# A change to a kernel

A Trainium2 kernel in raw Bass. Each change is traced through the code before it is run; then its result is given, and at the end why.

## The inputs

From the reference program:

~~~python
D_MODEL = 2048
BATCH = 1
SEQ = 256
DEPTH = 2
N_MIXERS = 2
BLOCK = 128
A_HEADS = 32
A_KV_HEADS = 4
A_HEAD_DIM = 64
A_GROUP = A_HEADS // A_KV_HEADS
WINDOW = 128
A_QKV_DIM = (A_HEADS + 2 * A_KV_HEADS) * A_HEAD_DIM
B_HEADS = 16
B_HEAD_DIM = 64
B_V_DIM = 2 * B_HEAD_DIM
B_QKV_DIM = B_HEADS * (2 * B_HEAD_DIM + 2 * B_HEAD_DIM + B_V_DIM)
P_HEADS = 8
N_KEYS = 128
N_EXPERTS = N_KEYS * N_KEYS
P_TOPK = 16
P_KEY_DIM = 256
P_HALF = P_KEY_DIM // 2
P_CHUNK = 128
LN_EPS = 1e-5
NEG = -1e30
ALPHA = (2.0 * DEPTH) ** 0.25
BETA = (8.0 * DEPTH) ** -0.25
N_A_LAYERS = (DEPTH + 1) // 2
N_B_LAYERS = DEPTH // 2
kernel_name = "hybrid_swa_sink_diffattn_peer_deepnorm"
_drawn_inputs = setup_inputs
def setup_inputs(seed: int = 0) -> dict:
    key = jax.random.key(seed)
    ks = jax.random.split(key, 20)
    f32 = jnp.float32
    D = D_MODEL
    nrm = lambda k, shape, scale: jax.random.normal(k, shape, f32) * scale
    return {
        'x': nrm(ks[0], (BATCH, SEQ, D), 1.0),
        'a_w_qkv': nrm(ks[1], (N_A_LAYERS, D, A_QKV_DIM), D ** -0.5),
        'a_sinks': nrm(ks[2], (N_A_LAYERS, A_HEADS), 0.5),
        'a_w_o': nrm(ks[3], (N_A_LAYERS, A_HEADS * A_HEAD_DIM, D), BETA * (A_HEADS * A_HEAD_DIM) ** -0.5),
        'b_w_qkv': nrm(ks[4], (N_B_LAYERS, D, B_QKV_DIM), D ** -0.5),
        'b_lambda_q1': nrm(ks[5], (N_B_LAYERS, B_HEAD_DIM), 0.1),
        'b_lambda_k1': nrm(ks[6], (N_B_LAYERS, B_HEAD_DIM), 0.1),
        'b_lambda_q2': nrm(ks[7], (N_B_LAYERS, B_HEAD_DIM), 0.1),
        'b_lambda_k2': nrm(ks[8], (N_B_LAYERS, B_HEAD_DIM), 0.1),
        'b_subln_g': 1.0 + nrm(ks[9], (N_B_LAYERS, B_V_DIM), 0.02),
        'b_w_o': nrm(ks[10], (N_B_LAYERS, B_HEADS * B_V_DIM, D), BETA * (B_HEADS * B_V_DIM) ** -0.5),
        'ln1_g': 1.0 + nrm(ks[11], (DEPTH, D), 0.02),
        'ln1_b': nrm(ks[12], (DEPTH, D), 0.02),
        'ln2_g': 1.0 + nrm(ks[13], (DEPTH, D), 0.02),
        'ln2_b': nrm(ks[14], (DEPTH, D), 0.02),
        'peer_w_q': nrm(ks[15], (DEPTH, D, P_HEADS * P_KEY_DIM), D ** -0.5),
        'peer_subkeys': nrm(ks[16], (DEPTH, P_HEADS, 2, N_KEYS, P_HALF), P_HALF ** -0.5),
        'peer_u': nrm(ks[17], (DEPTH, N_EXPERTS, D), D ** -0.5),
        'peer_v': nrm(ks[18], (DEPTH, N_EXPERTS, D), BETA * P_HEADS ** -0.5),
    }
def setup_inputs(seed=0):
    import zlib
    import numpy as np
    out = dict(_drawn_inputs(seed))
    spreads = {}
    factors = {'a_sinks': 3.848,
     'b_lambda_q1': 8.0,
     'b_lambda_q2': 3.446,
     'b_lambda_k2': 4.894,
     'b_subln_g': 7.927}
    for name, (base, spread) in spreads.items():
        noise = np.random.default_rng([zlib.crc32(name.encode()), seed]).standard_normal(out[name].shape)
        drawn = base * np.exp(spread * noise) if base else spread * noise
        out[name] = __import__('jax').numpy.asarray(drawn.astype(out[name].dtype))
    for name, factor in factors.items():
        out[name] = (out[name] * factor).astype(out[name].dtype)
    return out
~~~

## The kernel

This version passes the check below. Parts that the changes do not touch are left out, as marked.

~~~python
import math
from contextlib import ExitStack
import numpy as np
import concourse.bass as bass
from concourse import mybir
ALU = mybir.AluOpType
ACT = mybir.ActivationFunctionType
F32 = mybir.dt.float32
F32R = mybir.dt.float32r
U32 = mybir.dt.uint32
AX_X = mybir.AxisListType.X
P = 128
LN_EPS = 1e-5
# ... lines 14 to 19 stand in the diff
                  b_subln_g, b_w_o, ln1_g, ln1_b, ln2_g, ln2_b, peer_w_q, peer_subkeys, peer_u, peer_v, out):
    _, SEQ, D = x.shape
    DEPTH = ln1_g.shape[0]
    A_HEADS = a_sinks.shape[1]
    HD = b_lambda_q1.shape[1]
# ... lines 25 to 27 left out
    PH, NKEYS, PHALF = peer_subkeys.shape[1], peer_subkeys.shape[3], peer_subkeys.shape[4]
    HC = 2 * PH
    TOPK = 16
    PICKS = PH * TOPK
    T = SEQ // P
    KT = D // P
    ALPHA = (2.0 * DEPTH) ** 0.25
    SCALE = HD ** -0.5
    GROUP = 512
# ... lines 37 to 40 left out
    POOL_FROM = 1344
    assert T == 2 and D == 2048 and HD == 64 and PICKS == P and NKEYS == P and PHALF == P and DEPTH == 2
# ... lines 43 to 45 left out
    def stream(l):
        if l == 0:
            cols = [A_HEADS * HD] + [g * GROUP for g in range(4)]
        else:
            cols = [c * D + h * GROUP for h in range(4) for c in range(3)]
        out = [("qkv", col, q, g) for g, col in enumerate(cols) for q in range(CH)]
        n = len(cols)
        out += [("wo", g * GROUP, q, n + g) for g, q in LATE_PAIR]
        out += [("wq", g * GROUP, q, n + 4 + g) for g in range(4) for q in range(CH)]
        return out
    STREAM = [stream(l) for l in range(DEPTH)]
    C0 = [0, len(STREAM[0])]
# ... lines 58 to 64 stand in the diff
        return max(i for i, c in enumerate(STREAM[l]) if c[3] == g)
    def group_done(l, g):
        return C0[l] + last_chunk(l, g) + 1
    def dve_lows(c):
        return sum(STREAM[l][i][0] != "wq" for l in range(DEPTH) for i in range(len(STREAM[l])) if C0[l] + i < c)
# ... lines 70 to 81 left out
        last = 12 * 4 + 6
# ... lines 83 to 87 left out
    with ExitStack() as ctx:
        def sem(name):
            return ctx.enter_context(nc.semaphore(name))
        base = -(-nc.sbuf_base // 64) * 64
        top_of = [0]
        def at(name, offset, shape, dt=F32):
            size = int(np.prod(shape[1:])) * 4
            top_of[0] = max(top_of[0], offset + size)
            return nc.alloc_sbuf_tensor_at(name, shape, dt, offset=base + offset)
        K = 1024
        xt = at("xt", 0, [P, T, D])
# ... lines 99 to 102 left out
        xT_lo = at("xT_lo", 80 * K, [P, KT, T * P], F32R)
        oT_hi = at("oT_hi", 96 * K, [P, KT, T * P], F32R)
        oT_lo = at("oT_lo", 112 * K, [P, KT, T * P], F32R)
        qT = at("qT", 128 * K, [P, 2, BPG, T * P])
        kT = at("kT", 136 * K, [P, 2, BPG, T * P])
        vn = at("vn", 144 * K, [P, 2, T, GROUP])
        prob = at("prob", 152 * K, [P, 3, 4, 2 * P])
        pT = at("pT", 164 * K, [P, 2, 2, GROUP])
        orow = at("orow", 172 * K, [P, 2, GROUP])
        osq = at("osq", 176 * K, [P, GROUP])
        gb1 = at("gb1", 178 * K, [P, 2, D])
        skn = at("skn", 128 * K, [P, HC, PHALF])
        ring = at("ring", 96 * K, [P, RING, D])
        skT = at("skT", 160 * K, [P, HC, NKEYS])
        pqT = at("pqT", 168 * K, [P, 2, BPG, T * P])
# ... lines 118 to 124 stand in the diff
            small_at[0] += -(-int(np.prod(shape[1:])) * 4 // 32) * 32
            return t
# ... lines 127 to 132 stand in the diff
        sm = small("sm", [P, 8])
        mx = small("mx", [P, 2, 4])
        nm = small("nm", [P, 2, 4])
        rs = small("rs", [P, 2, 4])
        sk = small("sk", [P, 2, 4])
        rd = small("rd", [P, 2, 4])
        sq = small("sq", [P, 3, 4])
        stats = small("stats", [P, T, 4, 6])
        mv = small("mv", [P, T, 4])
        top = small("top", [P, 4, TOPK])
        topi = small("topi", [P, 4, TOPK], U32)
        topf = small("topf", [P, 4, TOPK])
        best = small("best", [P, 2, TOPK])
        pos = small("pos", [P, 3, 2 * TOPK], U32)
        posf = small("posf", [P, 2, 2 * TOPK])
        key = small("key", [P, 2, 2 * TOPK])
        gsum = small("gsum", [P, 2, PH])
        idx = small("idx", [P, T, PICKS], U32)
        idxs = small("idxs", [P, 2, RING], U32)
        gate = small("gate", [P, T, PICKS])
# ... lines 153 to 155 left out
        ps = ctx.enter_context(nc.psum_tensor("ps", [P, 8, 512], F32))
        x_in = [sem(f"x_in{t}") for t in range(T)]
        small_in = sem("small_in")
        gb_in = sem("gb_in")
# ... lines 160 to 165 left out
        rows_in = [sem(f"rows_in{r}") for r in range(RING)]
        slot_free = sem("slot_free")
        idx_staged = sem("idx_staged")
        gathers_begun = sem("gathers_begun")
        out_done = sem("out_done")
        const_pool = sem("const_pool")
        xT_done = sem("xT_done")
        xT_top = sem("xT_top")
# ... lines 174 to 195 left out
        ln_scaled = sem("ln_scaled")
        ln_done = sem("ln_done")
        ln_pool = sem("ln_pool")
        pool_step = sem("pool_step")
        skT_done = sem("skT_done")
        skT_moved = sem("skT_moved")
        rt_done = sem("rt_done")
        rt_moved = sem("rt_moved")
# ... lines 204 to 231 stand in the diff
                    if c >= 2:
                        sp.wait_ge(hi_done, c - 1)
                        sp.wait_ge(lo_pool, c - 1)
                        if dve_lows(c - 1) > dve_lows(c - 2):
                            sp.wait_ge(lo_dve, dve_lows(c - 1))
                    src = W[name, l].rearrange("(q k p) n -> q p k n", p=P, k=KK)[q][:, :, col:col + GROUP]
                    sp.dma_start(raw[:, c % 2], src).then_inc(w_in[c % 2], 16)
# ... lines 239 to 250 stand in the diff
            sp.wait_ge(out_done, 16 * T)
        @block.gpsimd
        def _(pool):
            pool.memset(ident[:], 0.0).then_inc(const_pool, 1)
            for m in range(2):
                pool.iota(mask[:, m, :], [[1, 2 * P]], base=-P, channel_multiplier=-1,
# ... lines 257 to 269 stand in the diff
            def low_part(l, i):
                c = C0[l] + i
                share = KK if STREAM[l][i][0] == "wq" else POOL_KK
                pool.wait_ge(hi_done, c + 1)
                if c >= 2:
                    pool.wait_ge(w_used, c - 1)
                r = c % 2
# ... lines 277 to 307 stand in the diff
                        for t in range(T):
                            norm_share(2 * T * l + t, t, gb1)
                    if i == WQ_SLOT[l] + 7:
# ... lines 311 to 327 stand in the diff
            a.dma_start(sink8[:], a_sinks[0:1, :].broadcast_to([P, A_HEADS])).then_inc(small_in, 16)
            for j, v in enumerate((b_lambda_q1, b_lambda_k1, b_lambda_q2, b_lambda_k2)):
                a.dma_start(lamv[:, j, :], v[0:1, :].broadcast_to([P, HD])).then_inc(small_in, 16)
            a.dma_start(subg[:], b_subln_g[0:1, :].broadcast_to([P, VD])).then_inc(small_in, 16)
            def high_part(c):
# ... lines 333 to 335 left out
                a.copy(w_hi[:, c % 2], raw[:, c % 2]).then_inc(hi_done, 1)
            def top_xT(n):
                for t in range(T):
                    for b in range(4):
                        a.wait_ge(xT_done, (n * T + t) * 4 + b + 1)
                        a.copy(xT_hi[:, 4 * b:4 * b + 4, t * P:(t + 1) * P],
                               ps[:, 4 * (1 - t) + b, :].rearrange("p (k n) -> p k n", n=P)).then_inc(xT_top, 1)
            def root(n):
                a.wait_ge(ln_var, n + 1)
                a.activation(mv[:, n % T, 2:3], mv[:, n % T, 1:2], ACT.Sqrt).then_inc(ln_root, 1)
            def move_group(l, g):
                if QKV[l] <= g < QKV[l] + 4:
                    return
                G = G0[l] + g
                lo = 2 * (G % 2)
                a.wait_ge(w_used, group_done(l, g))
                if g >= QKV[l] + 4:
                    j = g - QKV[l] - 4
                    if j >= 2:
                        a.wait_ge(rt_done, len(UNITS) * l + T * (j - 1))
                    dst = pqT[:, j % 2]
                elif l == 0 and g == 0:
                    a.copy(kT[:, 1, 0:2, :], ps[:, 0, :].rearrange("p (k n) -> p k n", n=T * P))
                    a.copy(vn[:, 0, :, 0:A_KV * HD], ps[:, 1, :].rearrange("p (t n) -> p t n", t=T)
# ... lines 360 to 366 left out
                elif l == 0:
                    if g - 1 >= 2:
                        a.wait_ge(sc_done, 4 * (g - 2))
                    dst = qT[:, (g - 1) % 2]
                else:
# ... lines 372 to 379 left out
                    dst = (qT if g % 3 == 0 else kT)[:, h % 2]
# ... lines 381 to 393 left out
            def move_turned(l, s, b):
# ... lines 395 to 399 left out
                if l == 0:
                    a.copy(pT[:, s % 2, b, :], ps[:, 6, :]).then_inc(pt_moved, 1)
                else:
                    a.copy(pT[:, s % 2, 0, 0:2 * P * (t + 1)], ps[:, 6, 0:2 * P * (t + 1)]).then_inc(pt_moved, 1)
            def unit(u):
                h, t = u // T, u % T
                a.wait_ge(ot_done, u + 1)
                a.copy(oT_hi[:, 4 * h:4 * h + 4, t * P:(t + 1) * P], ps[:, 7, :].rearrange("p (k n) -> p k n", n=P)
# ... lines 408 to 411 left out
            def route_scores(l, j):
                for t in range(T):
                    a.wait_ge(rt_done, len(UNITS) * l + T * j + t + 1)
# ... lines 415 to 420 stand in the diff
                    a.wait_ge(lam_dot, 2)
                    a.activation(sm[:, 2:4], sm[:, 0:2], ACT.Exp).then_inc(lam_exp, 1)
                top_xT(2 * l)
                for i in range(len(STREAM[l])):
                    if i == WQ_SLOT[l]:
                        for b in range(4):
                            a.wait_ge(skT_done, l * 4 + b + 1)
                            a.copy(skT[:, 4 * b:4 * b + 4, :], ps[:, 4 + b, :].rearrange("p (k n) -> p k n", n=P)
# ... lines 429 to 437 left out
                    if s3 is not None and l == 0:
                        t, hg = place(l, s3)
                        a.wait_ge(pv_done, s3 + 1)
                        a.copy(oT_hi[:, 2 * hg:2 * hg + 2, t * P:(t + 1) * P],
                               ps[:, 7, 0:2 * P].rearrange("p (j q) -> p j q", q=P)).then_inc(pv_top, 1)
# ... lines 443 to 455 left out
                    move_group(l, g)
                route_scores(l, PH // 2 - 1)
                for t in range(T):
# ... lines 459 to 466 stand in the diff
                    root(2 * T * l + T + t)
        @block.tensor
        def _(pe):
            def transpose_x(n):
# ... lines 471 to 477 stand in the diff
                        b = 4 * (1 - t) + k // 4
                        last = pe.transpose(ps[:, b, (k % 4) * P:(k % 4 + 1) * P], xt[:, t, k * P:(k + 1) * P],
                                            ident[:])
                        if k % 4 == 3:
                            last.then_inc(xT_done, 1)
                pe.wait_ge(xT_top, (n + 1) * 4 * T)
                pe.wait_ge(xT_rest, (n + 1) * 4 * T)
            def subkeys(l):
                pe.wait_ge(sk_in, 16 * (l + 1))
                for k in range(HC):
                    last = pe.transpose(ps[:, 4 + k // 4, (k % 4) * P:(k % 4 + 1) * P], skn[:, k, :], ident[:])
# ... lines 489 to 491 left out
            def product(out_ap, stationary, moving, start, stop):
                (s_hi, s_lo), (m_hi, m_lo) = stationary, moving
                pe.matmul(out_ap, s_hi, m_hi, start=start, stop=False, skip_group_check=True)
                pe.matmul(out_ap, s_hi, m_lo, start=False, stop=False, skip_group_check=True)
                return pe.matmul(out_ap, s_lo, m_hi, start=False, stop=stop, skip_group_check=True)
            def half_chunk(l, i, half):
# ... lines 498 to 509 left out
                lo = 2 * (G % 2)
                for kk in range(2 * half, 2 * half + 2):
# ... lines 512 to 516 left out
                    def cols(c0, n):
# ... lines 518 to 533 left out
            def scores(l, s):
# ... lines 535 to 537 left out
                buf = (s // 4) % 2
# ... lines 539 to 543 left out
                for m in range(4):
                    half = slice(HD * (m % 2), HD * (m % 2) + HD)
# ... lines 546 to 587 left out
            def unit(u):
# ... lines 589 to 592 left out
                for k in range(4):
                    last = pe.transpose(ps[:, 7, k * P:(k + 1) * P], orow[:, u % 2, k * P:(k + 1) * P], ident[:])
                last.then_inc(ot_done, 1)
            def route_products(l, j):
                pe.wait_ge(proj_free, G0[l] + QKV[l] + 4 + j + 1)
                if j >= 2:
                    pe.wait_ge(rt_moved, len(UNITS) * l + T * (j - 1))
                for t in range(T):
                    for b in range(BPG):
                        last = pe.matmul(ps[:, 4 + 2 * (j % 2) + t, b * P:(b + 1) * P],
# ... lines 603 to 608 stand in the diff
                    if i == WQ_SLOT[l]:
                        subkeys(l)
                        transpose_x(2 * l + 1)
# ... lines 612 to 627 left out
                        scores(l, s0)
                    j = i - WQ_SLOT[l]
                    if j > 0 and j % CH == 0:
# ... lines 631 to 636 stand in the diff
            def step(ins):
                ins.then_inc(dve_step, 1)
# ... lines 639 to 644 stand in the diff
                    return
                c = C0[l] + i
                v.wait_ge(hi_done, c + 1)
                if c >= 2:
                    v.wait_ge(w_used, c - 1)
                v.tensor_tensor(w_lo[:, c % 2, POOL_KK:KK, :], raw[:, c % 2, POOL_KK:KK, :],
                                w_hi[:, c % 2, POOL_KK:KK, :].bitcast(F32), ALU.subtract).then_inc(lo_dve, 1)
            def rest_xT(n):
                for t in range(T):
                    for b in range(4):
                        v.wait_ge(xT_top, (n * T + t) * 4 + b + 1)
                        at_ = (slice(None), slice(4 * b, 4 * b + 4), slice(t * P, (t + 1) * P))
                        v.tensor_tensor(xT_lo[at_], ps[:, 4 * (1 - t) + b, :].rearrange("p (k n) -> p k n", n=P),
                                        xT_hi[at_].bitcast(F32), ALU.subtract).then_inc(xT_rest, 1)
            def layer_norm(n, t, gb):
                step(v.bn_aggr(mv[:, t, 0:2], stats[:, t].rearrange("p a b -> p (a b)")))
                v.tensor_scalar(mv[:, t, 1:2], mv[:, t, 1:2], LN_EPS, None, ALU.add).then_inc(ln_var, 1)
# ... lines 662 to 674 stand in the diff
                G, c0 = G0[l] + g, (g - QKV[l]) * GROUP
                v.wait_ge(w_used, group_done(l, g))
                for t in range(T):
                    xs = xt[:, t, c0:c0 + GROUP]
                    last = v.scalar_tensor_tensor(out=xs, in0=xs, scalar=ALPHA, in1=ps[:, 2 * (G % 2) + t, :],
                                                  op0=ALU.mult, op1=ALU.add)
                last.then_inc(proj_free, 1)
                v.wait_ge(proj_free, G + 1)
                for t in range(T):
                    last = v.bn_stats(stats[:, t, g - QKV[l], :], xt[:, t, c0:c0 + GROUP])
                step(last)
            def bias(l, s):
# ... lines 687 to 700 left out
                if l == 0:
# ... lines 702 to 705 left out
                    v.tensor_scalar(sk_s, sk_s, SCALE, None, ALU.mult).then_inc(sc_ready, 1)
                else:
                    v.tensor_scalar(nm_s, mx_s, -SCALE, None, ALU.mult).then_inc(sc_ready, 1)
# ... lines 709 to 728 left out
            def move(l, s):
                t, hg = place(l, s)
                if l == 0:
                    v.wait_ge(pv_top, s + 1)
                    at_ = (slice(None), slice(2 * hg, 2 * hg + 2), slice(t * P, (t + 1) * P))
                    v.tensor_tensor(oT_lo[at_], ps[:, 7, 0:2 * P].rearrange("p (j q) -> p j q", q=P),
                                    oT_hi[at_].bitcast(F32), ALU.subtract).then_inc(pv_moved, 1)
# ... lines 736 to 742 left out
            def sub_norm(l, u):
# ... lines 744 to 749 left out
                v.tensor_scalar(sq[:, 0, :], sq[:, 0, :], 1.0 / VD, LN_EPS, ALU.mult, ALU.add).then_inc(sub_sq, 1)
# ... lines 751 to 754 left out
                v.tensor_tensor(o3, o3, subg[:].unsqueeze(1).broadcast_to([P, 4, VD]), ALU.mult).then_inc(sub_done, 1)
            def unit_rest(u):
                h, t = u // T, u % T
                v.wait_ge(ot_top, u + 1)
                at_ = (slice(None), slice(4 * h, 4 * h + 4), slice(t * P, (t + 1) * P))
                v.tensor_tensor(oT_lo[at_], ps[:, 7, :].rearrange("p (k n) -> p k n", n=P),
                                oT_hi[at_].bitcast(F32), ALU.subtract).then_inc(ot_rest, 1)
# ... lines 762 to 774 left out
            def route(l, j, t):
                v.wait_ge(rt_moved, len(UNITS) * l + T * j + t + 1)
# ... lines 777 to 783 left out
                at_ = slice(2 * TOPK * j, 2 * TOPK * (j + 1))
                v.tensor_tensor(gate[:, t, at_].rearrange("p (h k) -> p h k", h=2), best[:],
                                best[:, :, 0:1].broadcast_to([P, 2, TOPK]), ALU.subtract).then_inc(gate_sub, 1)
                v.tensor_scalar(pos[:, 1, :], pos[:, 0, :], 4, None, ALU.logical_shift_right)
                step(v.tensor_scalar(pos[:, 2, :], pos[:, 0, :], TOPK - 1, None, ALU.bitwise_and))
                step(v.tensor_copy(posf[:], pos[:, 1:3, :]))
                step(v.tensor_tensor(hot[:], posf[:].unsqueeze(3).broadcast_to([P, 2, 2 * TOPK, TOPK]),
                                     iota16[:].unsqueeze(1).unsqueeze(1).broadcast_to([P, 2, 2 * TOPK, TOPK]),
                                     ALU.is_equal))
                keys = topf[:].rearrange("p (h c) k -> p h c k", c=2)
                for c in range(2):
                    h4 = hot[:, c].rearrange("p (h n) k -> p h n k", h=2)
                    last = v.tensor_tensor(h4, h4, keys[:, :, c, :].unsqueeze(2).broadcast_to([P, 2, TOPK, TOPK]),
                                           ALU.mult)
                step(last)
                step(v.tensor_reduce(key[:], hot[:], AX_X, ALU.add))
                if l:
                    step(v.tensor_scalar(key[:, 1, :], key[:, 1, :], float(l * NKEYS * NKEYS), None, ALU.add))
                ins = v.scalar_tensor_tensor(out=idx[:, t, at_], in0=key[:, 0, :], scalar=float(NKEYS),
                                             in1=key[:, 1, :], op0=ALU.mult, op1=ALU.add)
# ... lines 804 to 840 stand in the diff
            step(v.tensor_scalar(sink8[:], sink8[:], 1.0 / SCALE, None, ALU.mult))
# ... lines 842 to 848 stand in the diff
                    step(v.tensor_tensor(sm[:, 4:5], sm[:, 3:4], sm[:, 2:3], ALU.subtract))
                    step(v.tensor_scalar(sm[:, 5:6], sm[:, 4:5], -(0.8 - 0.6 * math.exp(-0.3 * l)), None, ALU.add))
                rest_xT(2 * l)
                low_part(l, 0)
                for i in range(WQ_SLOT[l]):
# ... lines 854 to 856 left out
                    low_part(l, i + 1)
# ... lines 858 to 867 left out
                        bias(l, s0)
                residual(l, QKV[l] + 3)
# ... lines 870 to 898 stand in the diff
def kernel(**inputs):
    import numpy as _np
# ... lines 901 to 915 left out
~~~

## The check

Each version is built for the chip and then run in the instruction-level simulator with its race detector on. The run must end, and the outputs must be finite and agree with the reference within bounds. A version can fail by a data race, a semaphore race, a deadlock, NaN or inf, wrong values, a read of memory that it has not written, or a refusal by the build. The simulator fills memory that was never written with NaN and refuses most reads of bytes that still belong to an earlier tile.

## Change 1, to the kernel above

~~~diff
--- before.py
+++ after.py
@@ -14,6 +14,7 @@
 MASKED = -1e32
 LOWEST = -3.0e38
 RING = 8
+VRING = 4
 def alibi(n):
     return [float(s) for s in (2.0 ** (-8.0 * np.arange(1, n + 1) / n)).astype(np.float32)]
 def decoder_trunk(nc, x, a_w_qkv, a_sinks, a_w_o, b_w_qkv, b_lambda_q1, b_lambda_k1, b_lambda_q2, b_lambda_k2,
@@ -58,7 +59,13 @@
     G0 = [0, len(STREAM[0]) // CH]
     NCHUNKS = sum(len(s) for s in STREAM)
     QKV = [5, 12]
-    JOBS = 2 * T * PICKS
+    JOBS = T * PICKS
+    BATCHES = JOBS // RING
+    TB = BATCHES // T
+    VG = D // 2
+    VB = (D - VG) // P
+    SPREAD = 8
+    assert P // SPREAD == TB
     STEPS = 16
     WQ_SLOT = [CH * (QKV[l] + 4) for l in range(DEPTH)]
     def last_chunk(l, g):
@@ -118,7 +125,14 @@
         sc = at("sc", 176 * K, [P, 2, T, 4 * NKEYS])
         cand = at("cand", 184 * K, [P, T, 2, TOPK * TOPK])
         hot = at("hot", 188 * K, [P, 2, 2 * TOPK, TOPK])
-        gb2 = at("gb2", 176 * K, [P, 2, D])
+        spread = at("spread", 16 * K, [P, T, NKEYS, P])
+        onehot = at("onehot", 160 * K, [P, 2, 2, SPREAD, P])
+        vring = at("vring", 176 * K, [P, VRING, VG])
+        vblk = at("vblk", 144 * K, [P, VRING, D - VG])
+        pick = at("pick", 192 * K, [P, 2, PICKS], U32)
+        pickf = at("pickf", 193 * K, [P, 2, PICKS])
+        gb2 = at("gb2", 160 * K, [P, 2, D])
+        vout = at("vout", 64 * K, [P, VB, T * P])
         small_at = [194 * K]
         def small(name, shape, dt=F32):
             t = at(name, small_at[0], shape, dt)
@@ -127,6 +141,8 @@
         ident = small("ident", [P, P])
         mask = small("mask", [P, 2, 2 * P])
         iota16 = small("iota16", [P, TOPK])
+        iota_keys = small("iota_keys", [P, NKEYS])
+        pickT = small("pickT", [P, 3, P])
         sink8 = small("sink8", [P, A_HEADS])
         lamv = small("lamv", [P, 4, HD])
         subg = small("subg", [P, VD])
@@ -204,28 +220,41 @@
         gate_sub = sem("gate_sub")
         gate_exp = sem("gate_exp")
         routed = sem("routed")
+        vrows_in = [sem(f"vrows_in{r}") for r in range(VRING)]
+        vslot_free = sem("vslot_free")
+        vblk_in = [sem(f"vblk_in{r}") for r in range(VRING)]
+        vblk_used = sem("vblk_used")
+        picks_ready = sem("picks_ready")
+        pickT_done = sem("pickT_done")
+        pickT_moved = sem("pickT_moved")
+        onehot_ready = sem("onehot_ready")
+        spread_done = sem("spread_done")
+        spread_moved = sem("spread_moved")
+        gathered = sem("gathered")
+        vout_moved = sem("vout_moved")
+        vout_turned = sem("vout_turned")
         dots_kept = sem("dots_kept")
         gelu_done = sem("gelu_done")
         dve_step = sem("dve_step")
         W = {("qkv", 0): a_w_qkv[0], ("qkv", 1): b_w_qkv[0], ("wo", 0): a_w_o[0], ("wo", 1): b_w_o[0]}
         W.update({("wq", l): peer_w_q[l] for l in range(DEPTH)})
-        SHARED = [n for n in range(2 * T * DEPTH) if n % 4 != 2]
-        def shared_before(n):
-            return sum(m < n for m in SHARED)
         def ln_finished(eng, n):
             eng.wait_ge(ln_done, n + 1)
-            if n in SHARED:
-                eng.wait_ge(ln_pool, shared_before(n) + 1)
+            eng.wait_ge(ln_pool, n + 1)
         UNITS = [(j, t) for j in range(PH // 2) for t in range(T)]
+        DOTS = [(j, t) for t in range(T) for j in range(PH // 2)]
         UB = 2 * TOPK // RING
+        def gain_shift(eng, dst, g, b, l):
+            for j, v in enumerate((g, b)):
+                eng.dma_start(dst[:, j, :], v[l:l + 1, :].broadcast_to([P, D])).then_inc(gb_in, 16)
+        def vsum(t):
+            lo = 6 - 2 * t
+            return ps[:, lo:lo + 2, :].rearrange("p b n -> p (b n)")
         block = ctx.enter_context(nc.Block())
         @block.sync
         def _(sp):
             for t in range(T):
                 sp.dma_start(xt[:, t, :], x[0, t * P:(t + 1) * P, :]).then_inc(x_in[t], 16)
-            def gain_shift(dst, g, b, l):
-                for j, v in enumerate((g, b)):
-                    sp.dma_start(dst[:, j, :], v[l:l + 1, :].broadcast_to([P, D])).then_inc(gb_in, 16)
             for l in range(DEPTH):
                 for i, (name, col, q, _g) in enumerate(STREAM[l]):
                     c = C0[l] + i
@@ -239,12 +268,18 @@
                     if i == 8:
                         if l:
                             ln_finished(sp, 2 * T * l - 1)
-                        gain_shift(gb1, ln1_g, ln1_b, l)
+                        gain_shift(sp, gb1, ln1_g, ln1_b, l)
                     if i == WQ_SLOT[l] - 7:
                         sp.wait_ge(pv_moved, STEPS * (l + 1))
                         sp.dma_start(skn[:], peer_subkeys[l].rearrange("h c k d -> k (h c) d")).then_inc(sk_in, 16)
-                sp.wait_ge(routed, len(UNITS) * (l + 1))
-                gain_shift(gb2, ln2_g, ln2_b, l)
+                sp.wait_ge(slot_free, RING + JOBS * (l + 1))
+                experts = peer_v.rearrange("l e d -> (l e) d")
+                with sp.Fori(0, NKEYS // VRING) as it:
+                    for r in range(VRING):
+                        sp.wait_ge(vblk_used, it * VRING + l * NKEYS + r + 1)
+                        sp.dma_start(vblk[:, r, :], experts[bass.ds(it * (VRING * P) + (l * NKEYS + r) * P, P), VG:D]
+                                     ).then_inc(vblk_in[r], 16)
+                sp.wait_ge(vblk_used, NKEYS * (l + 1) + VRING)
             for t in range(T):
                 ln_finished(sp, 2 * T * (DEPTH - 1) + T + t)
                 sp.dma_start(out[0, t * P:(t + 1) * P, :], xt[:, t, :]).then_inc(out_done, 16)
@@ -257,13 +292,15 @@
                           allow_small_or_imprecise_dtypes=True).then_inc(const_pool, 1)
             pool.iota(iota16[:], [[1, TOPK]], base=0, channel_multiplier=0,
                       allow_small_or_imprecise_dtypes=True).then_inc(const_pool, 1)
-            pool.wait_ge(const_pool, 4)
+            pool.iota(iota_keys[:], [[1, NKEYS]], base=0, channel_multiplier=0,
+                      allow_small_or_imprecise_dtypes=True).then_inc(const_pool, 1)
+            pool.wait_ge(const_pool, 5)
             pool.affine_select(out=ident[:], in_=ident[:], compare_op=ALU.not_equal, fill=1.0, base=0,
                                pattern=[[-1, P]], channel_multiplier=1).then_inc(const_pool, 1)
             for m in range(2):
                 pool.affine_select(out=mask[:, m, :], in_=mask[:, m, :], compare_op=ALU.is_ge, fill=MASKED, base=P,
                                    pattern=[[-1, 2 * P]], channel_multiplier=1).then_inc(const_pool, 1)
-            pool.wait_ge(const_pool, 7)
+            pool.wait_ge(const_pool, 8)
             pool.affine_select(out=mask[:, 0, :], in_=mask[:, 0, :], compare_op=ALU.is_ge, fill=MASKED, base=-1,
                                pattern=[[1, 2 * P]], channel_multiplier=-1).then_inc(const_pool, 1)
             steps = [0]
@@ -277,31 +314,46 @@
                 pool.tensor_tensor(w_lo[:, r, 0:share, :], raw[:, r, 0:share, :],
                                    w_hi[:, r, 0:share, :].bitcast(F32), ALU.subtract).then_inc(lo_pool, 1)
             def norm_share(n, t, gb):
-                pool.wait_ge(ln_scaled, shared_before(n) + 1)
+                pool.wait_ge(ln_scaled, n + 1)
                 pool.wait_ge(gb_in, 32 * (n // T + 1))
                 xs = xt[:, t, POOL_FROM:D]
                 pool.tensor_tensor(xs, xs, gb[:, 0, POOL_FROM:D], ALU.mult).then_inc(pool_step, 1)
                 steps[0] += 1
                 pool.wait_ge(pool_step, steps[0])
                 pool.tensor_tensor(xs, xs, gb[:, 1, POOL_FROM:D], ALU.add).then_inc(ln_pool, 1)
-            def gather_batch(table, t, col, batch, half, it=0, stride=0):
+            def gather_u(t, col, batch, half, it=0, stride=0):
                 pool.tensor_copy(idxs[:, half, :], idx[:, t, bass.ds(it * (stride * RING) + col, RING)]
                                  ).then_inc(idx_staged, 1)
-                pool.wait_ge(idx_staged, it * stride + batch + 1)
+                pool.wait_ge(idx_staged, it * stride + batch // BATCHES * BATCHES + batch + 1)
                 for r in range(RING):
                     pool.wait_ge(slot_free, it * (stride * RING) + batch * RING + r + 1)
                     pool.sem_inc(gathers_begun, 1)
                     pool.indirect_dma_start(
-                        out=ring[:, r, :], out_offset=None, in_=table.rearrange("l e d -> (l e) d"),
+                        out=ring[:, r, :], out_offset=None, in_=peer_u.rearrange("l e d -> (l e) d"),
                         in_offset=bass.IndirectOffsetOnAxis(ap=idxs[:, half, r:r + 1], axis=0),
                     ).then_inc(rows_in[r], 16)
+            def gather_v(l, t, half, it):
+                picks = idx[:, t, bass.ds(it * (2 * RING) + half * RING, RING)]
+                pool.tensor_tensor(idxs[:, half, :], picks, picks, ALU.add).then_inc(idx_staged, 1)
+                pool.wait_ge(idx_staged, it * 2 + (2 * l + 1) * BATCHES + t * TB + half + 1)
+                for r in range(RING):
+                    pool.wait_ge(vslot_free, it * (2 * RING) + l * JOBS + t * PICKS + half * RING + r + 1)
+                    pool.sem_inc(gathers_begun, 1)
+                    pool.indirect_dma_start(
+                        out=vring[:, r % VRING, :], out_offset=None,
+                        in_=peer_v.rearrange("l e (h d) -> (l e h) d", d=VG),
+                        in_offset=bass.IndirectOffsetOnAxis(ap=idxs[:, half, r:r + 1], axis=0),
+                    ).then_inc(vrows_in[r % VRING], 16)
             for l in range(DEPTH):
-                b0 = l * JOBS // RING
+                b0 = l * BATCHES
+                def unit_routed(n):
+                    j, t = DOTS[n]
+                    pool.wait_ge(routed, len(UNITS) * l + UNITS.index((j, t)) + 1)
                 def early(b):
-                    j, t = UNITS[b // UB]
+                    j, t = DOTS[b // UB]
                     if b % UB == 0:
-                        pool.wait_ge(routed, len(UNITS) * l + b // UB + 1)
-                    gather_batch(peer_u, t, 2 * TOPK * j + (b % UB) * RING, b0 + b, b % 2)
+                        unit_routed(b // UB)
+                    gather_u(t, 2 * TOPK * j + (b % UB) * RING, b0 + b, b % 2)
                 for i in range(1 if l else 0, len(STREAM[l])):
                     low_part(l, i)
                     if i == WQ_SLOT[l]:
@@ -311,17 +363,18 @@
                         early(0)
                 for b in range(1, UB):
                     early(b)
-                for n, (j, t) in enumerate(UNITS[1:], 1):
-                    pool.wait_ge(routed, len(UNITS) * l + n + 1)
+                for n, (j, t) in enumerate(DOTS[1:], 1):
+                    unit_routed(n)
                     with pool.Fori(0, UB // 2) as it:
                         for half in range(2):
-                            gather_batch(peer_u, t, 2 * TOPK * j + half * RING, b0 + n * UB + half, half, it, 2)
-                for t in range(T):
-                    if t and l + 1 < DEPTH:
-                        low_part(l + 1, 0)
-                    with pool.Fori(0, PICKS // (2 * RING)) as it:
+                            gather_u(t, 2 * TOPK * j + half * RING, b0 + n * UB + half, half, it, 2)
+                for t in range(T):
+                    with pool.Fori(0, TB // 2) as it:
                         for half in range(2):
-                            gather_batch(peer_v, t, half * RING, b0 + (T + t) * (PICKS // RING) + half, half, it, 2)
+                            gather_v(l, t, half, it)
+                norm_share(2 * T * l + T, 0, gb2)
+                if l + 1 < DEPTH:
+                    low_part(l + 1, 0)
                 norm_share(2 * T * l + T + 1, 1, gb2)
         @block.scalar
         def _(a):
@@ -415,6 +468,15 @@
                     if j >= 2:
                         a.wait_ge(routed, len(UNITS) * l + T * (j - 2) + t + 1)
                     a.copy(sc[:, j % 2, t, :], ps[:, 4 + 2 * (j % 2) + t, :]).then_inc(rt_moved, 1)
+            def move_spread(l, t):
+                a.wait_ge(pickT_done, T * l + t + 1)
+                a.copy(pickT[:], ps[:, 4, 0:3 * P].rearrange("p (k n) -> p k n", n=P)).then_inc(pickT_moved, 1)
+                with a.Fori(0, TB) as it:
+                    for half in range(2):
+                        a.wait_ge(spread_done, it * 2 + 2 * TB * (T * l + t) + half + 1 + 4)
+                        a.copy(spread[:, t, :, bass.ds(it * SPREAD + 4 * half, 4)],
+                               ps[:, 4 + half, :].rearrange("p (q k) -> p k q", q=4)).then_inc(spread_moved, 1)
+            a.sem_inc(spread_moved, 2)
             high_part(0)
             for l in range(DEPTH):
                 if l == 1:
@@ -459,8 +521,15 @@
                     a.wait_ge(gate_sub, len(UNITS) * (l + 1) - T + t + 1)
                     a.activation(gate[:, t, :], gate[:, t, :], ACT.Exp).then_inc(gate_exp, 1)
                 for t in range(T):
-                    a.wait_ge(dots_kept, (l + 1) * T * (PICKS // RING) - (1 - t) * UB + 1)
+                    a.wait_ge(dots_kept, l * BATCHES + (t + 1) * TB + 1)
                     a.activation(act[:, t, :], act[:, t, :], ACT.Gelu).then_inc(gelu_done, 1)
+                    move_spread(l, t)
+                a.wait_ge(spread_done, 2 * T * TB * (l + 1) + 4)
+                gain_shift(a, gb2, ln2_g, ln2_b, l)
+                a.wait_ge(vblk_used, NKEYS * (l + 1) + VRING)
+                for b in range(4):
+                    a.copy(vout[:, 2 * b:2 * b + 2, :], ps[:, b, :].rearrange("p (k n) -> p k n", n=T * P)
+                           ).then_inc(vout_moved, 1)
                 if l + 1 < DEPTH:
                     high_part(C0[l + 1])
                 for t in range(T):
@@ -471,7 +540,7 @@
                 for t in range(T):
                     if n == 0:
                         pe.wait_ge(x_in[t], 16)
-                        pe.wait_ge(const_pool, 5)
+                        pe.wait_ge(const_pool, 6)
                     else:
                         ln_finished(pe, T * (n - 1) + t)
                     for k in range(KT):
@@ -603,6 +672,45 @@
                                          pqT[:, j % 2, b, t * P:(t + 1) * P], skT[:, 4 * j + b, :],
                                          start=True, stop=True)
                     last.then_inc(rt_done, 1)
+            def spread_weights(l, t):
+                pe.wait_ge(picks_ready, T * l + t + 1)
+                for n, rows in enumerate((pickf[:, 0, :], pickf[:, 1, :], act[:, t, :])):
+                    last = pe.transpose(ps[:, 4, n * P:(n + 1) * P], rows, ident[:])
+                last.then_inc(pickT_done, 1)
+                g0 = TB * (T * l + t)
+                with pe.Fori(0, TB // 2) as it:
+                    for buf in range(2):
+                        for half in range(2):
+                            pe.wait_ge(onehot_ready, it * 4 + 2 * (g0 + buf) + half + 1)
+                            pe.wait_ge(spread_moved, it * 4 + 2 * (g0 + buf) + half + 1)
+                            for q in range(4):
+                                last = pe.matmul(ps[:, 4 + half, q * P:(q + 1) * P],
+                                                 onehot[:, buf, 0, 4 * half + q, :],
+                                                 onehot[:, buf, 1, 4 * half + q, :], start=True, stop=True)
+                            last.then_inc(spread_done, 1)
+            def all_experts(l):
+                pe.wait_ge(spread_moved, 2 * TB * T * (l + 1) + 2)
+                def expert_block(r, at_, it, first=False):
+                    pe.wait_ge(vblk_in[r], it * 16 + 16 * (l * (NKEYS // VRING) + 1))
+                    for c in range(VB):
+                        last = pe.matmul(ps[:, c // 2, (c % 2) * T * P:(c % 2 + 1) * T * P],
+                                         vblk[:, r, c * P:(c + 1) * P], spread[:, :, at_, :],
+                                         start=first and c % 2 == 0, stop=False,
+                                         skip_group_check=True)
+                    last.then_inc(vblk_used, 1)
+                for r in range(VRING):
+                    expert_block(r, slice(r, r + 1), 0, first=(r == 0))
+                with pe.Fori(1, NKEYS // VRING) as it:
+                    for r in range(VRING):
+                        expert_block(r, bass.ds(it * VRING + r, 1), it)
+                pe.wait_ge(vout_moved, 4 * (l + 1))
+                for t in range(T):
+                    pe.wait_ge(gathered, T * l + t + 1)
+                    for c in range(VB):
+                        last = pe.transpose(vsum(t)[:, c * P:(c + 1) * P], vout[:, c, t * P:(t + 1) * P], ident[:])
+                    last.then_inc(vout_turned, 1)
+            pe.sem_inc(spread_done, 4)
+            pe.sem_inc(vblk_used, VRING)
             for l in range(DEPTH):
                 transpose_x(2 * l)
                 for i in range(len(STREAM[l])):
@@ -631,6 +739,9 @@
                         route_products(l, j // CH - 1)
                     half_chunk(l, i, 1)
                 route_products(l, PH // 2 - 1)
+                for t in range(T):
+                    spread_weights(l, t)
+                all_experts(l)
         @block.vector
         def _(v):
             own = [0]
@@ -639,6 +750,7 @@
                 own[0] += 1
                 v.wait_ge(dve_step, own[0])
             v.sem_inc(slot_free, RING)
+            v.sem_inc(vslot_free, VRING)
             v.sem_inc(dots_kept, 1)
             def low_part(l, i):
                 if STREAM[l][i][0] == "wq":
@@ -662,13 +774,10 @@
                 v.wait_ge(ln_root, n + 1)
                 step(v.reciprocal(mv[:, t, 3:4], mv[:, t, 2:3]))
                 ins = v.tensor_scalar(xt[:, t, :], xt[:, t, :], mv[:, t, 0:1], mv[:, t, 3:4], ALU.subtract, ALU.mult)
-                if n in SHARED:
-                    ins.then_inc(ln_scaled, 1)
-                    v.wait_ge(ln_scaled, shared_before(n) + 1)
-                else:
-                    step(ins)
+                ins.then_inc(ln_scaled, 1)
+                v.wait_ge(ln_scaled, n + 1)
                 v.wait_ge(gb_in, 32 * (n // T + 1))
-                cols = POOL_FROM if n in SHARED else D
+                cols = POOL_FROM
                 step(v.tensor_tensor(xt[:, t, 0:cols], xt[:, t, 0:cols], gb[:, 0, 0:cols], ALU.mult))
                 v.tensor_tensor(xt[:, t, 0:cols], xt[:, t, 0:cols], gb[:, 1, 0:cols], ALU.add).then_inc(ln_done, 1)
             def residual(l, g):
@@ -804,37 +913,55 @@
                 ins.then_inc(routed, 1)
                 v.wait_ge(routed, len(UNITS) * l + T * j + t + 1)
             def dot_batch(t, col, batch, it=0, stride=0):
-                v.wait_ge(dots_kept, it * stride + kept(batch) + 1)
+                v.wait_ge(dots_kept, it * stride + batch + 1)
                 for r in range(RING):
                     v.wait_ge(rows_in[r], it * (16 * stride) + 16 * (batch + 1))
                     v.tensor_tensor_reduce(ring[:, r, :], ring[:, r, :], xt[:, t, :], 1.0, 0.0, ALU.mult, ALU.add,
                                            act8[:, r:r + 1]).then_inc(slot_free, 1)
                 v.wait_ge(slot_free, it * (stride * RING) + (batch + 2) * RING)
                 v.tensor_copy(act[:, t, bass.ds(it * (stride * RING) + col, RING)], act8[:]).then_inc(dots_kept, 1)
-            def kept(batch):
-                l, b = divmod(batch, JOBS // RING)
-                return l * (JOBS // RING // 2) + b
             def weigh(l, t):
+                if T * l + t:
+                    v.wait_ge(pickT_done, T * l + t)
+                v.tensor_scalar(pick[:, 1, :], idx[:, t, :], NKEYS - 1, None, ALU.bitwise_and)
+                step(v.tensor_scalar(pick[:, 0, :], idx[:, t, :], 7, None, ALU.logical_shift_right))
+                step(v.tensor_scalar(pick[:, 0, :], pick[:, 0, :], NKEYS - 1, None, ALU.bitwise_and))
+                step(v.tensor_copy(pickf[:], pick[:]))
                 gate_h = gate[:, t, :].rearrange("p (h k) -> p h k", h=PH)
                 v.wait_ge(gate_exp, T * l + t + 1)
                 step(v.tensor_reduce(gsum[:, 0, :], gate_h, AX_X, ALU.add))
                 step(v.reciprocal(gsum[:, 1, :], gsum[:, 0, :]))
                 step(v.tensor_tensor(gate_h, gate_h, gsum[:, 1, :].unsqueeze(2).broadcast_to([P, PH, TOPK]), ALU.mult))
                 v.wait_ge(gelu_done, T * l + t + 1)
-                step(v.tensor_tensor(act[:, t, :], gate[:, t, :], act[:, t, :], ALU.mult))
-            def accumulate(l, t):
-                job0 = l * JOBS + (T + t) * PICKS
-                acc = ps[:, 4 * (1 - t):4 * (1 - t) + 4, :].rearrange("p b n -> p (b n)")
-                step(v.memset(acc, 0.0))
-                with v.Fori(0, PICKS // RING) as it:
-                    for r in range(RING):
-                        v.wait_ge(rows_in[r], it * 16 + 16 * (job0 // RING + 1))
-                        v.scalar_tensor_tensor(out=acc, in0=ring[:, r, :], scalar=act[:, t, bass.ds(it * RING + r, 1)],
-                                               in1=acc, op0=ALU.mult, op1=ALU.add).then_inc(slot_free, 1)
-                        v.wait_ge(slot_free, it * RING + job0 + RING + r + 1)
-                step(v.scalar_tensor_tensor(out=xt[:, t, :], in0=xt[:, t, :], scalar=ALPHA, in1=acc,
-                                            op0=ALU.mult, op1=ALU.add))
-                for c in range(4):
+                v.tensor_tensor(act[:, t, :], gate[:, t, :], act[:, t, :], ALU.mult).then_inc(picks_ready, 1)
+                v.wait_ge(pickT_moved, T * l + t + 1)
+            def one_hots(l, t, tok, buf, g, it, stride):
+                v.wait_ge(spread_done, it * (2 * stride) + 2 * g + 2)
+                for r in range(SPREAD):
+                    token = bass.ds(it * (stride * SPREAD) + tok + r, 1)
+                    v.tensor_scalar(onehot[:, buf, 0, r, :], iota_keys[:], pickT[:, 1, token], None, ALU.is_equal)
+                    last = v.tensor_scalar(onehot[:, buf, 1, r, :], iota_keys[:], pickT[:, 0, token],
+                                           pickT[:, 2, token], ALU.is_equal, ALU.mult)
+                    if r % 4 == 3:
+                        last.then_inc(onehot_ready, 1)
+            def add_rows(l, t, col, n, it, stride):
+                acc = vsum(t)
+                job = l * JOBS + t * PICKS + col
+                for r in range(n):
+                    v.wait_ge(vrows_in[r % VRING], it * (16 * stride // VRING) + 16 * ((job + r) // VRING + 1))
+                    v.scalar_tensor_tensor(out=acc, in0=vring[:, r % VRING, :],
+                                           scalar=act[:, t, bass.ds(it * stride + col + r, 1)],
+                                           in1=acc, op0=ALU.mult, op1=ALU.add).then_inc(vslot_free, 1)
+                    v.wait_ge(vslot_free, it * stride + job + r + 1 + VRING)
+            def add_half(l, t, half):
+                xs = xt[:, t, half * VG:(half + 1) * VG]
+                ins = v.scalar_tensor_tensor(out=xs, in0=xs, scalar=ALPHA, in1=vsum(t), op0=ALU.mult, op1=ALU.add)
+                if half == 0:
+                    ins.then_inc(gathered, 1)
+                    v.wait_ge(gathered, T * l + t + 1)
+                else:
+                    step(ins)
+                for c in range(2 * half, 2 * half + 2):
                     last = v.bn_stats(stats[:, t, c, :], xt[:, t, c * GROUP:(c + 1) * GROUP])
                 step(last)
             v.wait_ge(small_in, 6 * 16)
@@ -842,7 +969,7 @@
             for j in range(2):
                 v.tensor_tensor_reduce(lamv[:, 2 * j, :], lamv[:, 2 * j, :], lamv[:, 2 * j + 1, :], 1.0, 0.0, ALU.mult,
                                        ALU.add, sm[:, j:j + 1]).then_inc(lam_dot, 1)
-            v.wait_ge(const_pool, 8)
+            v.wait_ge(const_pool, 9)
             for l in range(DEPTH):
                 if l == 1:
                     v.wait_ge(lam_exp, 1)
@@ -870,29 +997,48 @@
                 for t in range(T):
                     layer_norm(2 * T * l + t, t, gb1)
                 rest_xT(2 * l + 1)
-                b0 = l * JOBS // RING
+                b0 = l * BATCHES
                 early = 0
                 for n, (j, t) in enumerate(UNITS):
                     route(l, j, t)
                     if n >= T and n < len(UNITS) - 1:
-                        te = UNITS[early // UB][1]
+                        je, te = DOTS[early // UB]
                         if early == 0:
                             for m in range(T):
                                 ln_finished(v, 2 * T * l + m)
-                        dot_batch(te, 2 * TOPK * UNITS[early // UB][0] + (early % UB) * RING, b0 + early)
+                        dot_batch(te, 2 * TOPK * je + (early % UB) * RING, b0 + early)
                         early += 1
                 while early % UB:
-                    j, t = UNITS[early // UB]
+                    j, t = DOTS[early // UB]
                     dot_batch(t, 2 * TOPK * j + (early % UB) * RING, b0 + early)
                     early += 1
-                for n in range(early // UB, len(UNITS)):
-                    j, t = UNITS[n]
-                    with v.Fori(0, UB) as it:
-                        dot_batch(t, 2 * TOPK * j, b0 + n * UB, it, 1)
-                for t in range(T):
-                    weigh(l, t)
-                for t in range(T):
-                    accumulate(l, t)
+                for n in range(early // UB, len(DOTS)):
+                    j, t = DOTS[n]
+                    if n == TB // UB:
+                        weigh(l, 0)
+                    with v.Fori(0, UB // 2) as it:
+                        for half in range(2):
+                            dot_batch(t, 2 * TOPK * j + half * RING, b0 + n * UB + half, it, 2)
+                            if t:
+                                b = (n - TB // UB) * UB + half
+                                one_hots(l, 0, b * SPREAD, half, T * TB * l + b, it, 2)
+                weigh(l, 1)
+                step(v.memset(vsum(0), 0.0))
+                with v.Fori(0, TB // 2) as it:
+                    for half in range(2):
+                        one_hots(l, 1, half * SPREAD, half, TB * (T * l + 1) + half, it, 2)
+                        add_rows(l, 0, half * VRING, VRING, it, 2 * VRING)
+                with v.Fori(0, TB // 2) as it:
+                    add_rows(l, 0, PICKS // 2, RING, it, RING)
+                add_half(l, 0, 0)
+                v.wait_ge(spread_moved, 2 * TB * T * (l + 1) + 2)
+                step(v.memset(vsum(1), 0.0))
+                with v.Fori(0, TB) as it:
+                    add_rows(l, 1, 0, RING, it, RING)
+                add_half(l, 1, 0)
+                for t in range(T):
+                    v.wait_ge(vout_turned, T * l + t + 1)
+                    add_half(l, t, 1)
                     layer_norm(2 * T * l + T + t, t, gb2)
 _INS = ['x', 'a_w_qkv', 'a_sinks', 'a_w_o', 'b_w_qkv', 'b_lambda_q1', 'b_lambda_k1', 'b_lambda_q2', 'b_lambda_k2',
         'b_subln_g', 'b_w_o', 'ln1_g', 'ln1_b', 'ln2_g', 'ln2_b', 'peer_w_q', 'peer_subkeys', 'peer_u', 'peer_v']
~~~

### Trace

1. Hunks in order.
   - Constants: JOBS=256, BATCHES=32, TB=16, UB=4, VG=1024, VB=8.
   - Buffers: spread 16–144K, onehot 160–176K, vring 176–192K, vblk 144–160K, pick 192K, pickf 193K, gb2 moved to 160K, vout 64–72K; smalls iota_keys and pickT.
   - Semaphores for the spread, block and row rings; every norm is now shared with Pool.
   - SP: expert block loop replaces the gb2 load. Pool: iota_keys, gather_u, gather_v, DOTS order.
   - ACT: move_spread, gb2 load, vout. PE: spread_weights, all_experts.
   - DVE: weigh, one_hots, add_rows, add_half, with `accumulate` removed.

2. const_pool: memset 1, masks 3, iota16 4, iota_keys 5, ident 6, masks 8, last select 9. The waits 5, 6, 8 and 9 match.

3. Smalls, in bytes: ident to iota_keys 3136, pickT to subg 3200, sm to rd 192, sq/stats/mv 288, top to topf 768, best to gsum 1088, idx/idxs/gate 2112, plus about 1056 for act and act8 (declared in left-out lines). About 11840 after 198656 gives 210496. The Trainium skill gives about 208 KiB usable, 212992. It fits unless `sbuf_base` is large; that value is not printed.

4. Does spread overwrite live bytes? For t=0 it takes 16–80K: raw, w_hi, w_lo, xT_hi. ACT writes after `spread_done`, which PE raises after its projections and routes. SP's next raw load waits for `vblk_used` of 128(l+1)+4, after every expert matmul. For t=1 it takes 80–144K, xT_lo and ring slots 0–5. Its copies follow `picks_ready` for t=1, which DVE raises after all 32 dot batches. Closed by that chain.

5. vblk covers ring slots 6 and 7. SP waits `slot_free` ≥ 8+256(l+1), met only when all dots of the layer have finished. Block k waits `vblk_used` ≥ k+1 with 4 initial, so block k-4 is consumed. PE at l=0: it=0 waits 16, it=31 waits 512; l=1 starts at 528. Counts agree.

6. onehot covers skT and pqT. DVE starts it after every route, hence after `rt_moved` and PE's products. gb2 lands there after `spread_done` ≥ 64(l+1)+4, the last one-hot read. The next skT copy follows transpose_x, whose `ln_finished` covers both gb2 readers.

7. vring overlays sc, cand, hot and gb1. Pool reaches gather_v only after waiting for every DOTS unit, including (3,1), the last in UNITS. The `ln_finished(v, ...)` before the first dot covers both readers of gb1, and the u batches wait on those dots. pick and pickf lie under gb1's tail; layer 1's gb1 load waits for norm 3.

8. Could idxs be overwritten under a gather? The first v batch writes half 0: u batch 31 was issued, so batch 30 was consumed. v batch 1 writes half 1: v batch 0's rows 4–7 needed `vslot_free` increments DVE makes after all dots, so u batch 31 is consumed too. Staged counts: l=0 u 1..32, v 33..64; l=1 u batch 32 waits 32+32+1=65, v starts at 97. All agree.

9. Row ring: job k waits `vslot_free` ≥ k+1 with 4 initial, so k-4 is used. add_rows first loop: it=0 half=0 waits 16, half=1 waits 32; it=7 half=1 waits 256. The second loop starts at job 64: 16·17=272. t=1 starts at job 128: 528. Scalars cover act columns 0–63, 64–127, then 0–127. The doubled index reaches 65534, exact, and selects columns 0–1023.

10. One-hot ring: group g waits `spread_done` ≥ 2g+2 with 4 initial, so g-2 is read. PE unit u waits onehot_ready ≥ u+1 and spread_moved ≥ u+1 with 2 initial, so u-2 left the bank. ACT waits u+5. Last of t=0: u=31, waits 32, 32, 36. Fori strides give +4 per trip on both sides. During dots, n=4..7 give b=0..15.

11. Bank 4 at t=1: PE's transposes wait only for `picks_ready`. Was ACT's last t=0 copy out of bank 4 finished? DVE's weigh(1) waits gelu_done 2, and ACT issues that Gelu after move_spread(0). The Trainium skill makes ACT a strict FIFO, and each copy's spread_moved increment comes before. pickT is likewise overwritten only after DVE's t=0 one-hots. PE's matmuls wait for one-hots issued after pickT_moved.

12. Other banks: vsum(0) is 6–7, untouched by PE until `gathered`. vsum(1) is 4–5, memset after `spread_moved` 64(l+1)+2. Experts use 0–3. ACT reads those after `vblk_used`, and PE proceeds after vout_moved. No two engines share a bank.

13. Accumulation: r=0 has start at even c, clearing the bank's bits; odd c finds clear bits and overwrites, and later blocks add. This is the Trainium skill's first idiom for two groups in a bank. No matmul sets stop; the skill gives last_mm no effect, and `skip_group_check=True` is passed.

14. Values: pick 0 is the high key, pick 1 the low. out[low, high] sums one-hot × weight; spread holds (low; t, high, token), all 128 tokens written. vblk partition is the low key, block is the high key. vout is dimension by token and is turned back before add_half. Moving step 16384 elements fits 16 bits.

15. vout overlays spread[0] only after all experts finish. xT_hi is rewritten after the vout transposes on PE.

16. gb_in has increments from SP and ACT. gb2 of layer 0 follows the waits for 32; gb1 of layer 1 follows norm 3, whose waits needed 64; the next gb2 follows the waits for 96. Each value has one origin.

17. Deadlock: Pool low_part(l+1,0) waits ACT's high_part, which waits SP's raw load, which waits PE's blocks; none waits for Pool's second norm. ACT runs vout and high_part before the roots, and DVE's vout_turned needs only vout and `gathered`. No cycle. Norm counts n+1 hold for ln_scaled and ln_pool.

18. DVE hazards: weigh steps each dependency, add_rows waits on every accumulation, add_half waits before bn_stats. Each form has at most one PSUM input.

19. No fault found. The riskiest access is spread[:, 1] over the ring, closed by `picks_ready` after the last dot. Remaining doubt is the tight space and the never-stopped groups. The forecast is a pass.

Verdict before the run: it passes the check (chance of passing: 77 in 100).

### Result

The version failed with a data race.

~~~text
PsumBankConflict: PSUM bank conflict (core 0): PE WRITE(ps) and the earlier DVE READ(ps) both use PSUM bank 4, partitions 0-31, and nothing orders them: the earlier instruction is DVE instruction #2015 and engine PE is only synchronized with DVE instructions through #2014.
Prior Instruction I-15901 : DVE TensorScalarPtr wait:S[vout_turned]>=2 out=[dt.float32@xt_49_set+3072:[[4096, 128], [1, 1024]]] in=[dt.float32@xt_49_set+3072:[[4096, 128], [1, 1024]], 1.4142135623730951, dt.float32@ps_set+2048:[[4096, 128], [1, 1024]]] op0=AluOpType.mult reverse0=False op1=AluOpType.add reverse1=False apply_transpose=False is_tensor_scalar_addr=False is_scalar_tensor_tensor=True is_tensor_tensor_scan=False negate_second_output=False  update:S[dve_step]++1
Current Instruction I-8219 :  PE Matmult wait:S[ln_pool]>=3 out=[dt.float32@ps_set+2048:[[4096, 128], [1, 128]]] in=[dt.float32@ident_80_set:[[128, 128], [1, 128]], dt.float32@xt_49_set:[[4096, 128], [1, 128]]] start_tensor_calc=True stop_tensor_calc=True is_transpose=True tile_size=(128, 128) tile_position=(0, 0) 
~~~

## Trying a fix

The PE write waits for `ln_pool` ≥ 3: it is `transpose_x(2)` at t=0, after `ln_finished` for norm 2, into banks 4 to 7. The earlier DVE read waits for `vout_turned` ≥ 2: it is `add_half(0, 1, 1)`, whose `vsum(1)` is banks 4 and 5. The new closing loop runs `layer_norm` for t=0 before that `add_half`, so norm 2 releases PE while token tile 1 is still in bank 4. PE is ordered only through #2014; the read is #2015. Change 1 set this off by placing `vsum(1)` there; the old t=1 accumulator used banks 0 to 3. Every read of both sums must precede `ln_done` 3. Two loops supply that. Moving `vsum(1)` to banks 0 to 3 would hit the experts' accumulators. No other printed place shows this slip.

~~~diff
--- before.py
+++ after.py
@@ -1040,4 +1040,5 @@
                     v.wait_ge(vout_turned, T * l + t + 1)
                     add_half(l, t, 1)
+                for t in range(T):
                     layer_norm(2 * T * l + T + t, t, gb2)
 _INS = ['x', 'a_w_qkv', 'a_sinks', 'a_w_o', 'b_w_qkv', 'b_lambda_q1', 'b_lambda_k1', 'b_lambda_q2', 'b_lambda_k2',
~~~

Each `add_half(l, t, 1)` waits for its own completion through `step`, so both PSUM reads precede the `ln_done` increment that PE awaits. `vout_turned` 2 needs only `vout_moved` and `gathered` 2, both independent of the norms, so no cycle arises. `stats` and `mv` are separate per t, and the order of `ln_var`, `ln_root`, `ln_scaled` and `ln_pool` stays. No space or count changes. The remaining risk is a fault in layer 1 that this stop hid. Chance of passing: 87 in 100.

The patched version passed the check.

The pass confirms that `ln_done` 3 now follows both `vsum` reads; it was not run on a chip. The patch cures the fault. It gives up running norm 2 before `vout_turned` 2 and the t=1 `add_half`, and likewise norm 6 in the last layer, where no `transpose_x` follows. A semaphore raised by that `add_half`, with a wait for it in `transpose_x`, would be another place to mend.

## Why change 1 failed

A semaphore orders PE only behind DVE work that precedes the increment, so the count that PE waits for before a bank's next write must be reached only after DVE's last read of that bank. In the earlier kernel `accumulate` read the banks that transpose t takes next, and norm 2 + t followed that read.

On a chip the transposes can overwrite the sums before DVE reads them. The Trainium skill's PSUM page says that a TensorE write and a VectorE read on one bank and quadrant at once raise `PSUM_COLLISION`.

The trace in hindsight. Step 12 went wrong at "No two engines share a bank." Its "vsum(1) is 4–5, memset after `spread_moved`" is true, but stops at the memset. It checked who used the banks before and during the sums, and assumed that nothing took them afterwards. Step 6 even named the next layer's `transpose_x` and its `ln_finished`, but only for gb2. Putting n=2, t=0 into `b = 4 * (1 - t) + k // 4` there would have shown the crossing.

Step 17 looked at that crossing between layers for deadlock only.

Step 10 is loosely worded: "+4 per trip on both sides" holds for PE and `one_hots`, but ACT's wait moves by `it * 2` over 16 trips. The counts still agree. The byte sum of step 3 and the ring counts of step 9 recount correctly.

To carry over. When a change moves an accumulator to other PSUM banks or delays its last read, find the next writer of those banks, in the following layer too, and check that the semaphore it waits for is raised after that read, for each t separately.
